# A change to a kernel

A Trainium2 kernel in raw Bass. Each change is traced through the code before it is run; then its result is given, and at the end why.

## The inputs

From the reference program:

~~~python
D_MODEL = 1024
BATCH = 1
SEQ = 2048
DEPTH = 1
DEC_BATCH = 8
DEC_SEQ = 1
PAST_LEN = 4096
PAGE_SIZE = 128
GLA_HEADS = 4
GLA_DV = D_MODEL // 2 // GLA_HEADS
GLA_DK = GLA_DV // 2
GLA_WIDTH = GLA_HEADS * GLA_DV
GLA_KWIDTH = GLA_HEADS * GLA_DK
GLA_RANK = 16
GLA_TAU = 16.0
GLA_CHUNK = 64
SWA_HEADS = 8
SWA_HD = 64
SWA_KV_HEADS = 2
SWA_GROUP = SWA_HEADS // SWA_KV_HEADS
SWA_WIDTH = SWA_HEADS * SWA_HD
SWA_KVWIDTH = SWA_KV_HEADS * SWA_HD
WINDOW = 128
MIX_WIDTH = GLA_WIDTH + SWA_WIDTH
EPS = 1e-6
NEG_INF = -1e30
SPLITS = (GLA_KWIDTH, GLA_KWIDTH, GLA_WIDTH, GLA_WIDTH, GLA_RANK,
          SWA_WIDTH, SWA_KVWIDTH, SWA_KVWIDTH, SWA_WIDTH)
IN_WIDTH = sum(SPLITS)
SPLIT_POINTS = [int(o) for o in np.cumsum(SPLITS)[:-1]]
kernel_name = "hymba_gla_swa_sink_step"
_drawn_inputs = setup_inputs
def setup_inputs(seed: int = 0) -> dict:
    key = jax.random.key(seed)
    ks = jax.random.split(key, 16)
    w_buf = min(WINDOW, PAST_LEN)
    f32 = jnp.float32
    return {
        "x_prompt": jax.random.normal(ks[0], (BATCH, SEQ, D_MODEL), f32),
        "x_sample": jax.random.normal(ks[1], (DEC_BATCH, DEC_SEQ, D_MODEL), f32),
        "state_gla": 0.5 * jax.random.normal(ks[2], (DEPTH, DEC_BATCH, GLA_HEADS, GLA_DK, GLA_DV), f32),
        "cache_win_k": jax.random.normal(ks[3], (DEPTH, DEC_BATCH, w_buf, SWA_KV_HEADS, SWA_HD), f32),
        "cache_win_v": jax.random.normal(ks[4], (DEPTH, DEC_BATCH, w_buf, SWA_KV_HEADS, SWA_HD), f32),
        "norm_in": 1.0 + 0.01 * jax.random.normal(ks[5], (DEPTH, D_MODEL), f32),
        "w_in": jax.random.normal(ks[6], (DEPTH, D_MODEL, IN_WIDTH), f32) * D_MODEL ** -0.5,
        "w_gate_up": jax.random.normal(ks[7], (DEPTH, GLA_RANK, GLA_KWIDTH), f32) * GLA_RANK ** -0.5,
        "b_gate": 0.1 * jax.random.normal(ks[8], (DEPTH, GLA_KWIDTH), f32),
        "gla_norm": 1.0 + 0.01 * jax.random.normal(ks[9], (DEPTH, GLA_DV), f32),
        "attn_sinks": 0.5 * jax.random.normal(ks[10], (DEPTH, SWA_HEADS), f32),
        "w_out": jax.random.normal(ks[11], (DEPTH, MIX_WIDTH, D_MODEL), f32) * MIX_WIDTH ** -0.5,
        "norm_f": 1.0 + 0.01 * jax.random.normal(ks[12], (D_MODEL,), f32),
    }
def setup_inputs(seed=0):
    import zlib
    import numpy as np
    out = dict(_drawn_inputs(seed))
    spreads = {}
    factors = {'norm_in': 3.645, 'gla_norm': 40.334, 'attn_sinks': 64.0, 'norm_f': 33.31}
    for name, (base, spread) in spreads.items():
        noise = np.random.default_rng([zlib.crc32(name.encode()), seed]).standard_normal(out[name].shape)
        drawn = base * np.exp(spread * noise) if base else spread * noise
        out[name] = __import__('jax').numpy.asarray(drawn.astype(out[name].dtype))
    for name, factor in factors.items():
        out[name] = (out[name] * factor).astype(out[name].dtype)
    return out
~~~

## The kernel

This version passes the check below. Parts that the changes do not touch are left out, as marked.

~~~python
from contextlib import ExitStack
import concourse.bass as bass
from concourse import mybir
F32 = mybir.dt.float32
F16 = mybir.dt.float16
BF16 = mybir.dt.bfloat16
I32 = mybir.dt.int32
ALU = mybir.AluOpType
ACT = mybir.ActivationFunctionType
AX = mybir.AxisListType
P = 128
D = 1024
DT = D // P
SEQ = 2048
NT = SEQ // P
# ... lines 16 to 18 left out
HG, DK, DV = 4, 64, 128
# ... lines 20 to 23 left out
GROUPS = [("gqk", 512), ("sq", 512), ("sklow", 272), ("gv", 512), ("gg", 512), ("sg", 512)]
COL = {}
# ... lines 26 to 29 left out
IN_W = _c
OUT_GROUPS = 2
# ... lines 32 to 37 left out
EXP_ONE = float(2 ** 23)
O_TOP = float(2 ** 14)
P_TOP = float(2 ** 14)
# ... lines 41 to 46 stand in the diff
WARM_UP = 24
S_LEVEL, S_STATE, S_LEAFK, S_INTER, S_LEAFQ = 0, 4, 5, 6, 7
class Tile:
    def __init__(self, off, j=None):
        self.off, self.j = off, j
        self.p = off % 2
# ... lines 53 to 58 left out
    def static(self):
# ... lines 60 to 68 left out
        self.sem, self.names = sem, names
    def at(self, name, t):
        return t.n * len(self.names) + (self.names.index(name) + 1)
    def wait(self, eng, name, t):
        if not (t.static and t.off < 0):
            eng.wait_ge(self.sem, self.at(name, t))
# ... lines 75 to 96 left out
def on_pe(n):
    return n in (0, NT - 1)
def bcast(ap, axis, n):
    ap = ap.unsqueeze(axis)
    shape = list(ap.shape)
    shape[axis] = n
    return ap.broadcast_to(shape)
def hymba_step_kernel(nc, xT_d, xq_d, xsT_d, xs_d, w_d, gin_d, gout_d, wgu_d, bg_d, sink_d, normf_d, normfT_d,
                      state_d, kcT_d, vc_d, sinks_s_d, ident_d, tri_d, lvl_d, leafscan_d, band_d, older_d, window_d,
                      y_d, ys_d, Sp_d, kp_d, vp_d, Ss_d, ksT_d, vs_d):
    with ExitStack() as ctx:
        def sb(name, shape, dt=F32):
            return ctx.enter_context(nc.sbuf_tensor(name, shape, dt))
        def sem(name):
            return ctx.enter_context(nc.semaphore(name))
# ... lines 112 to 146 left out
        PT = part(2 * 2 * 2 * P).bitcast(F16).rearrange("p (s m l h c) -> p s m l h c", s=2, m=2, l=2, h=2)
        assert at[0] == 4096
        EX = part(8 * FT * P).rearrange("p (s f c) -> p s f c", s=8, f=FT)
        PR = part(2 * 2 * P).rearrange("p (s h c) -> p s h c", s=2, h=2)
# ... lines 151 to 153 left out
        KST = part(HG * DK)
        k_last = part(P)
        assert at[0] <= 8192
# ... lines 157 to 163 stand in the diff
        band = sb("band_bf16", [P, 2, P], BF16)
        older = sb("older_key", [P, P])
        older16 = sb("older_slot", [P, P], F16)
# ... lines 167 to 193 left out
        amax = sb("row_max", [P, 4])
# ... lines 195 to 218 left out
        init = sem("init_done")
        scored = sem("score_scale")
        reader = {"bc": "dve", "gqk": "act", "sq": "dve", "sklow": "dve", "gv": "act", "gg": "act", "sg": "act"}
        pj_filled = [(u, n, reader[u]) for u, n in (
            ("bc", 0), ("sklow", 0), ("bc", 1), ("gqk", 0), ("sq", 0), ("sklow", 1), ("gv", 0), ("gqk", 1), ("sq", 1),
            ("gv", 1), ("gg", 0), ("sg", 0), ("gg", 1), ("sg", 1), ("bc", 2), ("gqk", 2))]
        for n in range(1, NT - 1):
            pj_filled += [(u, n + ahead, reader[u]) for u, ahead in (
                ("bc", 2), ("sq", 1), ("sklow", 1), ("gv", 1), ("gg", 1), ("sg", 1), ("gqk", 2))]
# ... lines 228 to 234 stand in the diff
                       [(u, n, "dve") for n in range(NT) for u in (
# ... lines 236 to 242 stand in the diff
                tr_filled += [("og0", n, "dve"), ("og1", n, "dve")]
        tr_filled += [("SU", NT - 1, "dve")]
        tr = Ring(banks[4:6], sem("turn_full"), {"act": sem("turn_freed_act"), "dve": sem("turn_freed_dve")}, tr_filled)
# ... lines 246 to 257 left out
        dve_g = Events(sem("dve_gla"), ["mz", "la", "lc", "scan", "D", "leaf", "Q", "QF", "L16"])
        pool_g = Events(sem("pool_gla"), ["leaf", "D"])
# ... lines 260 to 262 left out
        act_w = Events(sem("act_win"), ["p0", "p1", "p2", "p3", "es"])
        act_q = Events(sem("act_query_hi"), ["qh"])
        dve_k = Events(sem("dve_key_hi"), ["kh", "gh"])
        act_p = Events(sem("act_probs_hi"), ["h0", "h1", "h2", "h3"])
        dve_p = Events(sem("dve_probs"), ["k0", "k1", "k2", "k3"])
# ... lines 268 to 273 stand in the diff
                                        "gsc1", "isc", "hms", "hn0", "hn1", "hr", "y"])
        act_o = Events(sem("act_out"), ["oss", "oln", "oexp", "hi0", "hi1", "hss", "hln", "hexp"])
        kT_in = sem("sample_keys_in")
# ... lines 277 to 318 left out
        s_knew = sb("sample_k_new", [P, NS])
        s_vnew_t = sb("sample_v_new", [NS, P])
        s_vnew = s_vnew_t[:, :]
# ... lines 322 to 327 stand in the diff
            return (u // 2 * 2 + i) * KVH + u % 2
        def w_slice(g, w_in, w_out):
            if g < len(GROUPS):
                return w_in[:, :, COL[GROUPS[g][0]]:COL[GROUPS[g][0]] + GROUPS[g][1]]
            c = (g - len(GROUPS)) * D // OUT_GROUPS
            return w_out[:, :, c:c + D // OUT_GROUPS]
        def group_width(g):
            return GROUPS[g][1] if g < len(GROUPS) else D // OUT_GROUPS
# ... lines 336 to 356 left out
        def _(sp):
            def load_xT(t):
                n = t.tokens
                if not (t.static and t.off < 1):
                    dve_u.wait(sp, "lo", t + -1)
                if t.sample:
                    sp.dma_start(xT[:, :, 0:n], xsT_d).then_inc(xT_in, 16)
                else:
                    sp.dma_start(xT[:, :, :], xT_d[bass.ds(t.n, 1)].rearrange("a p d c -> (a p) d c")
                                 ).then_inc(xT_in, 16)
            def load_xq(t):
                n = t.tokens
                if not (t.static and t.off < 1):
                    act_u.wait(sp, "ssq", t + -1)
                src = xs_d if t.sample else xq_d[bass.ds(t.n, 1)].rearrange("a p c -> (a p) c")
                sp.dma_start(xq[0:n, :], src).then_inc(xq_in, 16)
            def load_w(i):
                g = PREP[i]
                n = group_width(g)
                off = DT * (COL[GROUPS[g][0]] if g < len(GROUPS) else IN_W + (g - len(GROUPS)) * D // OUT_GROUPS)
# ... lines 377 to 402 left out
            def store_y(t):
                dve_o.wait(sp, "y", t)
                sp.dma_start(y_d[bass.ds(t.n, 1)].rearrange("a p c -> (a p) c"), xres).then_inc(y_out, 16)
            def turn_rows(t):
                at_ring.wait_full(sp, "y1", t + -1)
                for l, (dst, ready) in enumerate(((ogT_hi, (act_o, "hi1")), (ogT_lo, (dve_o, "gsc1")))):
# ... lines 409 to 428 stand in the diff
                    dve_u.wait(sp, "lo", t + 2)
                    sp.dma_start(s_states_at[1], state_d[:, NS // 2:NS]).then_inc(state_in, 16)
                    pj.wait_full(sp, "sq", t + 2)
# ... lines 432 to 454 left out
            pj.wait_freed(sp, "kv3", s)
# ... lines 456 to 460 left out
            sp.wait_ge(y_out, 16 * NT)
            sp.wait_ge(tail_out, 16 * (HG + KVH + 1 + 4 + 1))
        @block.tensor
        def _(pe):
# ... lines 465 to 471 left out
            def bc(t):
                n = t.tokens
                pj.wait_free(pe, "bc", t)
                dve_u.wait(pe, "diag", t)
                nc.tensor.matmul(pj.bank("bc", t)[:, 0:n], ones[0:n, :].broadcast_to([n, P]), diag[0:n, 0:n],
                                 start=True, stop=True).then_inc(pj.full, 1)
# ... lines 478 to 522 left out
            def proj(t, name, d1=DT, between={}):
# ... lines 524 to 541 left out
            def scores(t, pair):
# ... lines 543 to 545 left out
                if pair == 0:
                    pj.wait_freed(pe, "sq", t)
                    pj.wait_freed(pe, "sklow", t)
                    if not (t.static and t.off == 0):
                        win_kept.wait(pe, "win", t + -1)
                for i in range(2):
                    for step, (lq, lk) in enumerate(((0, 0), (0, 1), (1, 0))):
                        for h, name in enumerate(units):
                            r = h * HD
                            mm = nc.tensor.matmul(at_ring.bank(name, t)[:, i * 2 * P:(i + 1) * 2 * P],
                                                  q16[r:r + HD, t.p, lq, 2 * pair + i, :], k16[r:r + HD, t.p, lk, :],
# ... lines 557 to 562 stand in the diff
                act_w.wait(pe, f"p{u}", t)
                bank = tr.bank(name, t)
                for i in range(2):
                    tp = nc.tensor.transpose(bank[:, i * P:i * P + P], PR[:, u % 2, i, :], ident[:, :])
                tp.then_inc(tr.full, 1)
            def values(t, u):
                if u == 0:
                    if t.static and t.off == 0:
                        pe.wait_ge(z_taken, 1)
                    else:
                        dve_o.wait(pe, "sg", t + -1)
                if u == 0:
                    dve_v.wait(pe, "vl", t)
                dve_p.wait(pe, f"k{u}", t)
# ... lines 577 to 583 left out
                mm.then_inc(pe_pv.sem, 1)
            def turn_low(t):
                tr.wait_free(pe, "glT", t)
                pj.wait_freed(pe, "sklow", t + 1)
                nc.tensor.transpose(tr.bank("glT", t).bitcast(F16)[0:STACK, 0:P], glow16[:, 1 - t.p, :],
                                    ident16[:, :]).then_inc(tr.full, 1)
# ... lines 590 to 609 left out
            def leaf_scores(t):
                for h in range(2):
                    at_ring.wait_free(pe, f"leaf{h}", t)
                dve_g.wait(pe, "leaf", t)
                for f in range(FT):
                    for h in range(2):
                        r = h * DK
                        mm = nc.tensor.matmul(at_ring.bank(f"leaf{h}", t)[:, f * P:f * P + P],
                                              EX[r:r + DK, S_LEAFK, f, :], QL[r:r + DK, f, :], start=True, stop=True)
                        if f == FT - 1:
                            mm.then_inc(at_ring.full, 1)
            def level_scores(t, name, l0):
                at_ring.wait_free(pe, name, t)
                dve_g.wait(pe, "QF", t)
                bank = at_ring.bank(name, t)
                for l in range(2):
                    for f in range(FT):
                        c = (l * FT + f) * P
                        mm = nc.tensor.matmul(bank[:, c:c + P], EX[:, l0 + l, f, :],
                                              QE[:, l0 + l, f].rearrange("p h c -> p (h c)"), start=True, stop=True)
                mm.then_inc(at_ring.full, 1)
            def turn_keys(t):
                tr.wait_free(pe, "KST", t)
                dve_g.wait(pe, "QF", t)
                for f in range(FT):
                    tp = nc.tensor.transpose(tr.bank("KST", t)[:, f * P:f * P + P], EX[:, S_STATE, f, :], ident[:, :])
                tp.then_inc(tr.full, 1)
            def gla_out(t):
                if not (t.static and t.off == 0):
                    dve_o.wait(pe, "gg", t + -1)
                    tr.wait_freed(pe, "SU", t + -1)
                at_ring.wait_freed(pe, "L2", t)
# ... lines 642 to 653 left out
            def state_update(t):
                tr.wait_free(pe, "SU", t)
                tr.wait_freed(pe, "KST", t)
# ... lines 657 to 662 left out
            def turn_out(t, g):
# ... lines 664 to 666 left out
                dve_o.wait(pe, f"gsc{g}", t)
# ... lines 668 to 672 left out
            def out_proj(t, g, d0=0, d1=DT):
# ... lines 674 to 711 left out
            def s_scores():
                bank = s_begin("sc")
                pj.wait_freed(pe, "sq", S)
# ... lines 715 to 729 left out
            def s_turn_probs():
                bank = s_begin("pT")
                after(pe, "dve_pn")
                nc.tensor.transpose(bank[:, 0:NS * 8], s_p, ident[0:NS * 8, 0:NS * 8]).then_inc(pj.full, 1)
            def s_values():
                bank = s_begin("pv")
                pj.wait_freed(pe, "pT", S)
# ... lines 737 to 745 left out
            def s_gv(d0, d1):
                if d0 == 0:
                    dve_o.wait(pe, "gg", S + -2)
# ... lines 749 to 751 left out
            def s_gla_out(b0, b1):
                bank = pj.bank("o", S)
                if b0 == 0:
                    s_begin("o")
                    pj.wait_freed(pe, "kv3", S)
# ... lines 757 to 804 left out
            proj(Tile(1), "gqk", between={0: [(bound, 6)], 1: [(gram, 7)], 2: [(bound, 7)]})
            pe.wait_ge(init, 1)
            scores(Tile(0), 0)
            proj(Tile(1), "sq", between={0: [(first_gate_up, ())]})
# ... lines 809 to 844 stand in the diff
                state_update(t)
                proj_rest(nxt, "gg", 3)
                if early:
                    proj(nxt, "sg", 5)
                    turn_out(t, 0)
                    turn_out(t, 1)
                    proj_rest(nxt, "sg", 5)
                    out_proj(t, 0, 0, 5)
# ... lines 853 to 888 left out
            values(t, 2)
            values(t, 3)
            turn_keys(t)
            proj(S, "sq")
            gla_out(t)
            s_outer(0)
            s_outer(1)
            s_scores()
# ... lines 897 to 913 stand in the diff
        def _(act):
            def square_rows(t):
# ... lines 916 to 918 left out
            def norm_rows(t):
# ... lines 920 to 923 left out
                nc.scalar.activation(s[:, 3:4], s[:, 2:3], ACT.Exp, scale=-0.5).then_inc(act_u.sem, 1)
            def split_u(t):
                n = t.tokens
                pj.wait_freed(act, "bc", t)
                if not (t.static and t.off < 2):
                    pj.wait_full(act, "sg", t + -2)
                nc.scalar.copy(u_hi[:, t.p, :, 0:n], xT[:, :, 0:n]).then_inc(act_u.sem, 1)
            def take_qk(t):
# ... lines 932 to 935 left out
                nc.scalar.activation(gk[:, t.p, :, 0:n], bank[:, 2:4, 0:n], ACT.Identity,
                                     scale=inv[:, 0:1]).then_inc(pj.freed["act"], 1)
            def take_sq(t):
                n = t.tokens
                pj.wait_full(act, "sq", t)
                bank = pj.bank("sq", t)[:, :].rearrange("p (f c) -> p f c", f=4)
                if t.sample:
                    after(act, "pool_qsz")
                    for h in range(KVH):
                        r = h * HD
                        q = nc.scalar.activation(s_qs[r:r + HD].rearrange("p (b c) -> p b c", b=NS)[
                            :, :, GRP * h:GRP * h + GRP], bank[r:r + HD, :, 0:n].rearrange("p f b -> p b f"),
                            ACT.Identity, scale=invq[r:r + HD, 1:2])
                    q.then_inc(pj.freed["act"], 1)
                else:
                    nc.scalar.activation(q16[:, t.p, 0], bank, ACT.Identity, scale=V_UNIT).then_inc(act_q.sem, 1)
            def take_gate(t, g):
                n, name = t.tokens, ("gg", "sg")[g]
                pj.wait_full(act, name, t)
                if g == 0 and t.n > 0:
# ... lines 956 to 962 stand in the diff
                pj.wait_full(act, "gv", t)
                nc.scalar.activation(gv[:, t.p, :], pj.bank("gv", t)[:, :], ACT.Identity, scale=inv[:, 3:4]
                                     ).then_inc(pj.freed["act"], 1)
            def take_low(t):
                tr.wait_full(act, "glT", t)
                nc.scalar.copy(glT16[:, :], tr.bank("glT", t).bitcast(F16)[0:STACK, 0:P]).then_inc(tr.freed["act"], 1)
            def first_take_low():
                act.wait_ge(low_turned, 1)
                nc.scalar.copy(glT16[:, :], accS[:, :].bitcast(F16)[0:STACK, 0:P]).then_inc(low_taken, 1)
            def log_gate(t):
# ... lines 973 to 978 left out
                nc.scalar.activation(EX[:, 1], EX[:, 1], ACT.Exp, scale=-1.0).then_inc(act_g.sem, 1)
                act_g.wait(act, "ez", t)
                nc.scalar.activation(EX[:, 1], EX[:, 1], ACT.Ln, bias=1.0).then_inc(act_g.sem, 1)
            def decays(t):
# ... lines 983 to 987 left out
                nc.scalar.activation(EX[:, S_LEAFQ], EX[:, S_LEAFQ], ACT.Exp, scale=1 / TAU).then_inc(act_g.sem, 1)
                pool_g.wait(act, "D", t)
                dve_g.wait(act, "D", t)
                nc.scalar.activation(EX[:, 0:5], EX[:, 0:5], ACT.Exp, scale=1 / TAU).then_inc(act_g.sem, 1)
            def probs(t, u):
                at_ring.wait_freed(act, f"s{u}", t)
                for i in range(2):
                    k = head(u, i)
                    e = nc.scalar.activation(PR[:, u % 2, i, :], PR[:, u % 2, i, :], ACT.Exp, scale=-1.0,
                                             bias=wst[:, 0, k:k + 1], accum_out=wst[:, 1, k:k + 1])
                e.then_inc(act_w.sem, 1)
            def probs_hi(t, u):
                tr.wait_full(act, f"pt{u}", t)
                if u >= 2:
                    pe_pv.wait(act, f"pv{u - 2}", t)
                elif not (t.static and t.off == 0):
# ... lines 1004 to 1009 stand in the diff
            def take_kst(t):
                tr.wait_full(act, "KST", t)
                nc.scalar.copy(KST[:, :], tr.bank("KST", t)[:, 0:2 * P]).then_inc(tr.freed["act"], 1)
            def head_norm(t):
# ... lines 1014 to 1019 left out
                dve_o.wait(act, "oms", t)
                nc.scalar.activation(ost[0:n, 2, :], ost[0:n, 1, :], ACT.Ln).then_inc(act_o.sem, 1)
                act_o.wait(act, "oln", t)
                nc.scalar.activation(ost[0:n, 3, :], ost[0:n, 2, :], ACT.Exp, scale=-0.5).then_inc(act_o.sem, 1)
            def take_out(t, g):
# ... lines 1025 to 1027 left out
                nc.scalar.copy(ogT_hi[:, 4 * g:4 * g + 4, 0:n], bank[:, :, 0:n]).then_inc(act_o.sem, 1)
            def split_out(t):
                dve_o.wait(act, "rscs", t)
# ... lines 1031 to 1039 left out
            def final_root(t):
                n = t.tokens
                dve_o.wait(act, "hms", t)
                nc.scalar.activation(hst[0:n, 2:3], hst[0:n, 1:2], ACT.Ln).then_inc(act_o.sem, 1)
                act_o.wait(act, "hln", t)
                nc.scalar.activation(hst[0:n, 3:4], hst[0:n, 2:3], ACT.Exp, scale=-0.5).then_inc(act_o.sem, 1)
# ... lines 1046 to 1108 left out
            for i in range(NG):
# ... lines 1110 to 1116 left out
                if i == 3:
                    take_sq(Tile(0))
                if i == 5:
                    first_take_low()
                    take_gv(Tile(0))
                if i == 6:
                    take_qk(Tile(1))
# ... lines 1124 to 1149 stand in the diff
                    take_gate(t, 1)
                    nc.scalar.preload_act_table_set(LOG_EXP_SET)
                else:
                    take_gv(nxt)
                take_kst(t)
                take_low(t)
                if early:
                    square_rows(t + 2)
                head_norm(t)
                log_gate(nxt)
                if early:
                    take_out(t, 0)
                    take_out(t, 1)
# ... lines 1163 to 1168 stand in the diff
                decays(nxt)
                if early:
                    split_u(t + 2)
# ... lines 1172 to 1211 left out
        def _(dve):
# ... lines 1213 to 1222 left out
            def mean_square(t):
                s = xst[0:t.tokens, t.p]
                act_u.wait(dve, "ssq", t)
                V.tensor_scalar(s[:, 1:2], s[:, 0:1], 1.0 / D, EPS, ALU.mult, ALU.add).then_inc(dve_u.sem, 1)
            def norm_x(t):
# ... lines 1228 to 1230 left out
                if not (t.static and t.off == 0):
                    pj.wait_full(dve, "bc", t + -1)
                V.tensor_scalar(diag[0:n, 0:n], ident[0:n, 0:n], s[:, 5:6], None, ALU.mult).then_inc(dve_u.sem, 1)
            def scale_u(t):
                n = t.tokens
                dve.wait_ge(xT_in, (t.n + 1) * 16)
                pj.wait_full(dve, "bc", t)
# ... lines 1238 to 1241 left out
            def split_u(t):
                n = t.tokens
                act_u.wait(dve, "hi", t)
                V.tensor_tensor(u_lo[:, t.p, :, 0:n], xT[:, :, 0:n], u_hi[:, t.p, :, 0:n],
                                ALU.subtract).then_inc(dve_u.sem, 1)
            def take_kv(t):
# ... lines 1248 to 1262 left out
                V.scalar_tensor_tensor(out=g[:, 32:32 + RANK], in0=low, scalar=V_UNIT, in1=g[:, 0:RANK],
                                       op0=ALU.mult, op1=ALU.subtract).then_inc(pj.freed["dve"], 1)
            def split_v(t):
# ... lines 1266 to 1268 left out
                V.tensor_tensor(vdiff[:, :], vf[:, 1 - t.p], vf[:, t.p], ALU.subtract).then_inc(dve_v.sem, 1)
# ... lines 1270 to 1273 left out
                V.tensor_tensor(v[:, 3], vdiff[:, :], v[:, 2], ALU.subtract).then_inc(dve_v.sem, 1)
            def take_sq(t):
                act_q.wait(dve, "qh", t)
                V.scalar_tensor_tensor(out=q16[:, t.p, 1], in0=pj.bank("sq", t)[:, :].rearrange(
                    "p (f c) -> p f c", f=GRP), scalar=V_UNIT, in1=q16[:, t.p, 0], op0=ALU.mult, op1=ALU.subtract
                                       ).then_inc(pj.freed["dve"], 1)
# ... lines 1280 to 1296 left out
            def sums(t):
                act_g.wait(dve, "l1", t)
                dve_g.wait(dve, "mz", t)
                V.tensor_tensor(EX[:, 2], EX[:, 2], EX[:, 1], ALU.subtract).then_inc(dve_g.sem, 1)
# ... lines 1301 to 1310 left out
                V.tensor_tensor(EX[:, S_STATE], bsum[:, :, P - 1:P].broadcast_to([P, FT, P]), bsum[:, :, :],
                                ALU.subtract).then_inc(dve_g.sem, 1)
            def factors(t):
                act_g.wait(dve, "leaf", t)
                V.tensor_tensor(QL, gq[:, t.p], EX[:, S_LEAFQ], ALU.mult)
                V.tensor_tensor(EX[:, S_LEAFK], EX[:, S_LEAFK], gk[:, t.p], ALU.mult).then_inc(dve_g.sem, 1)
                act_g.wait(dve, "E", t)
                for l, s in enumerate(LEVELS):
                    for h in range(2):
                        r = h * DK
                        late = lambda ap: ap.rearrange("p f (b c) -> p f b c", c=2 * s)[:, :, :, s:2 * s]
                        V.tensor_tensor(QE[r:r + DK, l, :, h, :].rearrange("p f (b c) -> p f b c", c=s),
                                        late(gq[r:r + DK, t.p]), late(EX[r:r + DK, l]), ALU.mult)
                V.tensor_tensor(EX[:, S_INTER], EX[:, S_INTER], gq[:, t.p], ALU.mult).then_inc(dve_g.sem, 1)
                dve_g.wait(dve, "Q", t)
                V.tensor_tensor(EX[:, 0:5], EX[:, 0:5], bcast(gk[:, t.p], 1, 5), ALU.mult).then_inc(dve_g.sem, 1)
            def assemble_leaves(t):
                for h in range(2):
                    at_ring.wait_full(dve, f"leaf{h}", t)
                    V.tensor_tensor(heads_of(h), at_ring.bank(f"leaf{h}", t)[:, 0:FT * P].rearrange(
                        "p (f c) -> p f c", f=FT), bcast(leafmask[:, :], 1, FT), ALU.mult
                                    ).then_inc(at_ring.freed["dve"], 1)
            def assemble_levels(t):
                at_ring.wait_freed(dve, "leaf1", t)
                at_ring.wait_full(dve, "L1", t)
# ... lines 1336 to 1339 left out
                at_ring.wait_freed(dve, "L1", t)
                at_ring.wait_full(dve, "L2", t)
                if not (t.static and t.off == 0):
                    pe_pv.wait(dve, "pv3", t + -1)
# ... lines 1344 to 1357 left out
            def update_state(t):
# ... lines 1359 to 1363 left out
                    up = V.scalar_tensor_tensor(out=s, in0=s, scalar=dec[r:r + DK, f:f + 1],
                                                in1=bank[r:r + DK, f * DV:f * DV + DV], op0=ALU.mult, op1=ALU.add)
# ... lines 1366 to 1374 stand in the diff
                V.tensor_copy(wst[:, 3, u:u + 1], nsink[:, u:u + 1])
                V.copy_predicated(bank[:, :, P:2 * P], bcast(older[:, :].bitcast(I32), 1, 2), bank[:, :, 0:P]
# ... lines 1377 to 1379 left out
                for i in range(2):
                    k = head(u, i)
                    m = V.tensor_tensor_reduce(PR[:, u % 2, i, :], bank[:, i, P:2 * P], band[:, first], nsig[:, :],
                                               nsink[:, k:k + 1], ALU.add, ALU.min, wst[:, 0, k:k + 1])
                m.then_inc(at_ring.freed["dve"], 1)
            def take_pt(t, u):
                act_p.wait(dve, f"h{u}", t)
                V.scalar_tensor_tensor(out=PT[:, u % 2, 0, 1], in0=tr.bank(f"pt{u}", t)[:, 0:2 * P].rearrange(
# ... lines 1388 to 1393 stand in the diff
            def sink_steps(t):
                at_ring.wait_freed(dve, "s3", t)
                V.tensor_tensor(wst[:, 2, :], wst[:, 0, :], sink[:, :], ALU.add).then_inc(dve_w.sem, 1)
            def denominators(t):
                act_w.wait(dve, "es", t)
                V.tensor_tensor(wst[:, 4, :], wst[:, 1, :], wst[:, 2, :], ALU.add).then_inc(dve_w.sem, 1)
                dve_w.wait(dve, "den", t)
                V.reciprocal(wst[:, 5, :], wst[:, 4, :]).then_inc(dve_w.sem, 1)
            def gate_window(t):
                n = t.tokens
                pool_w.wait(dve, "gs", t)
                pe_pv.wait(dve, "pv3", t)
                V.scalar_tensor_tensor(out=gates[0:n, 512:1024], in0=accS[0:n, :], scalar=vsc[0:n, :],
                                       in1=gates[0:n, 512:1024], op0=ALU.mult, op1=ALU.mult).then_inc(dve_o.sem, 1)
                dve_o.wait(dve, "sg", t)
                V.tensor_reduce(amax[0:n, 0:1], gates[0:n, 512:1024], AX.X, ALU.max, apply_absolute_value=True
                                ).then_inc(dve_o.sem, 1)
            def mean_heads(t):
                o = ost[0:t.tokens]
                act_o.wait(dve, "oss", t)
                V.tensor_scalar(o[:, 1, :], o[:, 0, :], 1.0 / DV, EPS, ALU.mult, ALU.add).then_inc(dve_o.sem, 1)
            def gate_gla(t):
# ... lines 1416 to 1420 left out
                for h in range(HG):
                    g = gates[0:n, h * DV:h * DV + DV]
                    gg = V.scalar_tensor_tensor(out=g, in0=accG[0:n, h * DV:h * DV + DV], scalar=o[:, 5, h:h + 1],
                                                in1=g, op0=ALU.mult, op1=ALU.mult)
                gg.then_inc(dve_o.sem, 1)
            def scale_rows(t):
                n = t.tokens
                a = amax[0:n]
                dve_o.wait(dve, "gg", t)
                V.tensor_reduce(a[:, 1:2], gates[0:n, 0:512], AX.X, ALU.max, apply_absolute_value=True
                                ).then_inc(dve_o.sem, 1)
                dve_o.wait(dve, "am", t)
                V.tensor_scalar(a[:, 2:3], a[:, 0:1], a[:, 1:2], 1e-30, ALU.max, ALU.max).then_inc(dve_o.sem, 1)
                dve_o.wait(dve, "amc", t)
                V.reciprocal(a[:, 3:4], a[:, 2:3]).then_inc(dve_o.sem, 1)
                dve_o.wait(dve, "rsc", t)
                V.tensor_scalar(a[:, 1:2], a[:, 3:4], O_TOP, None, ALU.mult).then_inc(dve_o.sem, 1)
                dve_o.wait(dve, "rscs", t)
                for g in range(2):
                    c = slice(g * 512, g * 512 + 512)
                    if on_pe(t.n):
                        V.tensor_scalar(gates[:, c], gates[:, c], a[:, 1:2], None, ALU.mult).then_inc(dve_o.sem, 1)
                    else:
                        act_o.wait(dve, f"hi{g}", t)
                        V.scalar_tensor_tensor(out=og_rows[:, 1, c], in0=gates[:, c], scalar=a[:, 1:2],
                                               in1=og_rows[:, 0, c], op0=ALU.mult, op1=ALU.subtract
                                               ).then_inc(dve_o.sem, 1)
                V.tensor_scalar(isc[0:n, :], inv[0:n, NG - 2:NG], a[:, 2:3], 1.0 / O_TOP, ALU.mult, ALU.mult
                                ).then_inc(dve_o.sem, 1)
            def take_out(t, g):
# ... lines 1451 to 1453 left out
                V.tensor_tensor(ogT_lo[:, 4 * g:4 * g + 4, 0:n], bank[:, :, 0:n], ogT_hi[:, 4 * g:4 * g + 4, 0:n],
                                ALU.subtract).then_inc(tr.freed["dve"], 1)
            def residual(t, groups=range(OUT_GROUPS)):
                n = t.tokens
                dve.wait_ge(xres_in, (t.n + 1) * 16)
                dve_o.wait(dve, "isc", t)
                for g in groups:
                    at_ring.wait_full(dve, f"y{g}", t)
                    x = xres[0:n, g * 512:g * 512 + 512]
                    V.scalar_tensor_tensor(out=x, in0=at_ring.bank(f"y{g}", t)[0:n, :], scalar=isc[0:n, g:g + 1],
                                           in1=x, op0=ALU.mult, op1=ALU.add).then_inc(at_ring.freed["dve"], 1)
            def final_mean(t):
                h = hst[0:t.tokens]
                act_o.wait(dve, "hss", t)
                V.tensor_scalar(h[:, 1:2], h[:, 0:1], 1.0 / D, EPS, ALU.mult, ALU.add).then_inc(dve_o.sem, 1)
            def final_scale(t):
# ... lines 1470 to 1473 left out
                V.scalar_tensor_tensor(out=xres[0:n, :], in0=xres[0:n, :], scalar=h[:, 5:6], in1=normf[0:n, :],
                                       op0=ALU.mult, op1=ALU.mult).then_inc(dve_o.sem, 1)
# ... lines 1476 to 1479 left out
            def power_steps(total, col, done, n0):
                half_exp, unscale, scale = (col[:, k:k + 1].bitcast(I32) for k in (1, 2, 3))
# ... lines 1482 to 1560 left out
            def s_take_probs():
                pj.wait_full(dve, "pT", S)
                s_freed(V.tensor_copy(s_pT, pj.bank("pT", S)[:, 0:8 * NS].rearrange("p (b h) -> p b h", b=NS)))
# ... lines 1564 to 1568 left out
                    g = V.tensor_tensor(s_og[r:r + HD, 4:8, :], pj.bank("pv", S)[r:r + HD, 0:8 * NS].rearrange(
                        "p (b h) -> p h b", b=NS)[:, GRP * h:GRP * h + GRP, :], s_gates[r:r + HD, 4:8, :], ALU.mult)
# ... lines 1571 to 1579 left out
                s_freed(V.tensor_scalar(s_on[:, 1, :], pj.bank("ss", S)[:, 0:NS * HG], 1.0 / DV, EPS, ALU.mult,
                                        ALU.add))
# ... lines 1582 to 1589 left out
            def s_split_out():
                after(dve, "dve_gg")
                pj.wait_freed(dve, "pv", S)
# ... lines 1593 to 1667 left out
            for i in range(3, NG):
# ... lines 1669 to 1692 left out
                if i == 3:
# ... lines 1694 to 1701 left out
                    V.tensor_scalar(nsink[:, :], sink[:, :], -1.0, None, ALU.mult).then_inc(init, 1)
            def body(t):
                nxt = t + 1
# ... lines 1705 to 1736 stand in the diff
                    mean_square(t + 2)
                gate_window(t)
                mean_heads(t)
# ... lines 1740 to 1742 left out
                if early:
                    take_out(t, 0)
                    take_out(t, 1)
                    norm_x(t + 2)
                sums(nxt)
# ... lines 1748 to 1756 stand in the diff
                    if t.n != NT - 2:
                        factors(nxt)
                    if t.n + 3 <= NT:
                        mean_square(t + 3)
                        norm_x(t + 3)
                    residual(t)
# ... lines 1763 to 1776 left out
            assemble_leaves(t)
# ... lines 1778 to 1789 left out
            s_states(1)
            s_row_max()
            take_out(t, 0)
# ... lines 1793 to 1806 stand in the diff
            residual(t, [1])
            final_mean(t)
            final_scale(t)
# ... lines 1810 to 1812 left out
        def _(pool):
            G = nc.gpsimd
            def differences(t):
                dve_g.wait(pool, "scan", t)
                b = lsum[:, :, :].rearrange("p f (b c) -> p (f b) c", c=LEAF)
                G.tensor_tensor(EX[:, S_LEAFQ].rearrange("p f (b c) -> p (f b) c", c=LEAF), b,
                                b[:, :, LEAF // 2 - 1:LEAF // 2].broadcast_to([P, FT * P // LEAF, LEAF]),
                                ALU.subtract).then_inc(pool_g.sem, 1)
# ... lines 1821 to 1823 left out
            def gates_over_sums(t):
                dve_w.wait(pool, "rden", t)
                pj.wait_freed(pool, "sg", t)
                g = gates[:, 512:1024].rearrange("p (h c) -> p h c", h=8)
                G.tensor_tensor(g, g, bcast(wst[:, 5, :], 2, HD), ALU.mult).then_inc(pool_w.sem, 1)
            def split_gate_weight():
# ... lines 1830 to 1838 left out
                G.tensor_tensor(wgu16[64:STACK, :], w, wgu16[64:STACK, :], ALU.subtract).then_inc(z_split, 1)
            split_gate_weight()
            pool.wait_ge(w_lo_done, NG)
            G.memset(QE, 0.0).then_inc(init, 1)
# ... lines 1843 to 1865 left out
            pool_w.wait(pool, "gs", Tile(NT - 1))
# ... lines 1867 to 1872 left out
            pj.wait_full(pool, "sq", S)
# ... lines 1874 to 1880 left out
def _columns():
    import numpy as np
    heads = np.concatenate([np.arange(HD) + HD * (GRP * kv + f) for f in range(GRP) for kv in range(KVH)])
    gq, gk, gv, gg, low, sq, sk, sv, sg = np.split(
# ... lines 1885 to 1959 left out
~~~

## The check

Each version is built for the chip and then run in the instruction-level simulator with its race detector on. The run must end, and the outputs must be finite and agree with the reference within bounds. A version can fail by a data race, a semaphore race, a deadlock, NaN or inf, wrong values, a read of memory that it has not written, or a refusal by the build. The simulator fills memory that was never written with NaN and refuses most reads of bytes that still belong to an earlier tile. The race detector takes semaphore waits and drains, with what follows from them, as order. Queue order serves between TensorE's matmuls and transposes, except in the row-tile case below; on another engine it does not order a compute instruction's write after an earlier compute instruction's read, whatever the distance. It also counts as data races, when nothing orders them, two engines on one PSUM bank and 32-partition quadrant, reads included; two matmuls from different row tiles of one tiling mode into one bank and quadrant; and two Pool instructions in which different Q7 cores both read or both write the same 16 partitions, the cores being counted from each operand's start partition. A wait on an engine's compute instruction covers its earlier compute instructions. Most reads of SBUF or PSUM bytes last written under another tensor's name are refused, padding included.

## Change 1, to the kernel above

~~~diff
--- before.py
+++ after.py
@@ -41,6 +41,7 @@
 V_UNIT = float(2.0 ** -15)
 SCORE_FLOOR = float(2.0 ** -60)
 LOG_EXP_SET = "natural_log_exp_and_others"
+SILU_SET = "silu_and_others"
 PREP = [2, 0, 1, 3, 4, 5, 6, 7]
 STAGE_OF = [2, 3, 1, 0, 2, 3, 1, 0]
 DVE_LEVELS = 2
@@ -157,7 +158,8 @@
         lsum = sb("decay_sum_leaf", [P, FT, P])
         ogT_hi = sb("ogT_hi", [P, DT, P], F16)
         ogT_lo = sb("ogT_lo", [P, DT, P], F16)
-        junk = sb("junk", [P, D], BF16)
+        junk = ogT_hi[:, :, :].rearrange("p d c -> p (d c)").bitcast(BF16)
+        pr16 = sb("win_p_rows_hi_lo", [P, 2, 2, 2, P], F16)
         glT = sb("g_lowT", [RANK, NS])
         glT16 = sb("g_lowT_hi_lo_hi", [STACK, P], F16)
         ident = sb("ident", [P, P])
@@ -228,7 +230,7 @@
         pj_filled += [(u, NT, who) for u, who in (
             ("kt", "act"), ("sklow", "act"), ("low", "act"), ("z", "dve"),
             ("gates", "act"), ("sq", "act"), ("kv0", "dve"), ("kv1", "dve"), ("sc", "act"),
-            ("kv2", "dve"), ("kv3", "dve"), ("pT", "dve"), ("o", "dve"), ("pv", "dve"), ("ss", "dve"),
+            ("kv2", "dve"), ("pT", "dve"), ("kv3", "dve"), ("o", "dve"), ("pv", "dve"), ("ss", "dve"),
             ("y", "dve"), ("hs", "dve"))]
         pj = Ring(banks[0:2], sem("proj_full"), {"act": sem("proj_freed_act"), "dve": sem("proj_freed_dve")}, pj_filled)
         at_ring = Ring(banks[2:4], sem("attn_full"), {"dve": sem("attn_freed_dve")},
@@ -236,7 +238,9 @@
                            "s0", "s1", "s2", "s3", "leaf0", "leaf1", "L1", "L2", "y0", "y1")])
         tr_filled = []
         for n in range(NT):
-            tr_filled += [(f"pt{u}", n, "dve") for u in range(4)] + [("KST", n, "act")]
+            if on_pe(n):
+                tr_filled += [(f"pt{u}", n, "dve") for u in range(4)]
+            tr_filled += [("KST", n, "act")]
             if n < NT - 1:
                 tr_filled += [("glT", n, "act"), ("z", n, "dve"), ("SU", n, "dve")]
             if on_pe(n):
@@ -268,6 +272,8 @@
         dve_v = Events(sem("dve_values"), ["vd", "vh", "vl"])
         v_last = sem("last_v")
         og_turned = sem("out_rows_turned")
+        pr_split = sem("probs_rows_split")
+        pr_turned = sem("probs_rows_turned")
         pe_pv = Events(sem("pe_pv"), ["pv0", "pv1", "pv2", "pv3"])
         pe_o = Events(sem("pe_gla_out"), ["o"])
         dve_o = Events(sem("dve_out"), ["sg", "amw", "oms", "on0", "on1", "orstd", "gg", "am", "amc", "rsc", "rscs", "gsc0",
@@ -322,6 +328,8 @@
         def after(eng, step):
             who, name = step.split("_")
             smp[who].wait(eng, name, Tile(0))
+        def prob_unit(t, u):
+            return 4 * (t.n - 1) + u + 1
         def s_state(b):
             return s_states_at[b // (NS // 2)][:, b % (NS // 2)]
         def head(u, i):
@@ -409,20 +417,32 @@
                     ready[0].wait(sp, ready[1], t)
                     sp.dma_start(dst[:, :, :], og_rows[:, l], transpose=True).then_inc(og_turned, 16)
                 sp.wait_ge(og_turned, 32 * t.n)
+            def turn_prob_rows(t, u):
+                if u >= 2:
+                    pe_pv.wait(sp, f"pv{u - 2}", t)
+                else:
+                    pe_pv.wait(sp, f"pv{u + 2}", t + -1)
+                sp.wait_ge(pr_split, prob_unit(t, u))
+                sp.dma_start(PT[:, u % 2, 0].rearrange("p l h c -> p (l h) c"),
+                             pr16[:, u % 2].rearrange("p l h c -> p (l h c)"), transpose=True).then_inc(pr_turned, 16)
             def body(t):
                 if t.n > 0:
+                    for u in range(4):
+                        turn_prob_rows(t, u)
                     store_y(t + -1)
                     sp.wait_ge(y_out, t.n * 16)
                 sp.dma_start(xres, xq_d[bass.ds(t.n, 1)].rearrange("a p c -> (a p) c")).then_inc(xres_in, 16)
                 if t.n == 0:
                     load_xT(t + 2)
                     load_xq(t + 2)
-                if t.n + 3 <= NT:
+                    load_xq(t + 3)
                     load_xT(t + 3)
-                if not on_pe(t.n):
+                else:
+                    if t.n + 3 <= NT:
+                        load_xT(t + 3)
                     turn_rows(t)
-                if t.n + 3 <= NT:
-                    load_xq(t + 3)
+                    if t.n + 3 <= NT:
+                        load_xq(t + 3)
                 if t.n == NT - 2:
                     act_u.wait(sp, "ssq", t + 2)
                     sp.dma_start(s_states_at[0], state_d[:, 0:NS // 2]).then_inc(state_in, 16)
@@ -557,6 +577,8 @@
                                                   start=step == 0, stop=step == 2)
                             if i == 1 and step == 2:
                                 mm.then_inc(at_ring.full, 1)
+            def first_scores(t):
+                scores(t, 0)
             def turn_probs(t, u):
                 name = f"pt{u}"
                 tr.wait_free(pe, name, t)
@@ -809,36 +831,40 @@
             def body(t):
                 nxt = t + 1
                 early = t.static and t.off == 0
-                if not early:
-                    scores(t, 0)
-                    bc(t + 2)
-                    proj(nxt, "sq")
-                turn_probs(t, 0)
-                turn_probs(t, 1)
-                scores(t, 1)
                 if early:
+                    turn_probs(t, 0)
+                    turn_probs(t, 1)
+                    scores(t, 1)
                     proj(nxt, "gv")
                     proj(t, "gg")
+                    values(t, 0)
+                    values(t, 1)
+                    leaf_scores(t)
+                    turn_probs(t, 2)
+                    turn_probs(t, 3)
+                    proj(t, "sg")
+                    values(t, 2)
+                    level_scores(t, "L1", 0)
+                    values(t, 3)
+                    level_scores(t, "L2", 2)
+                    turn_keys(t)
+                    turn_low(t)
                 else:
+                    bc(t + 2)
+                    proj(nxt, "sq", between={0: [(first_scores, t)]})
+                    scores(t, 1)
                     proj(nxt, "sklow")
                     proj(nxt, "gv", 4)
-                values(t, 0)
-                values(t, 1)
-                if early:
                     leaf_scores(t)
-                turn_probs(t, 2)
-                turn_probs(t, 3)
-                if early:
-                    proj(t, "sg")
-                else:
-                    leaf_scores(t)
+                    values(t, 0)
+                    values(t, 1)
                     proj_rest(nxt, "gv", 4)
-                values(t, 2)
-                level_scores(t, "L1", 0)
-                values(t, 3)
-                level_scores(t, "L2", 2)
-                turn_keys(t)
-                turn_low(t)
+                    level_scores(t, "L1", 0)
+                    level_scores(t, "L2", 2)
+                    turn_keys(t)
+                    turn_low(t)
+                    values(t, 2)
+                    values(t, 3)
                 proj(nxt, "gg", 3)
                 gate_up(t)
                 gla_out(t)
@@ -897,17 +923,18 @@
             turn_out(t, 0)
             turn_out(t, 1)
             s_outer(2)
+            out_proj(t, 0, 0, 3)
+            s_turn_probs()
+            out_proj(t, 0, 3, 4)
             s_outer(3)
             state_update(t)
-            out_proj(t, 0, 0, 4)
-            s_turn_probs()
             for k in range(4):
                 out_proj(t, 0, 4 + k, 5 + k)
                 s_gla_out(2 * k, 2 * k + 2)
             s_values()
-            out_proj(t, 1, 0, 2)
+            out_proj(t, 1, 0, 3)
             s_sum("ss", "dve_sq", s_on[:, 0, :])
-            out_proj(t, 1, 2)
+            out_proj(t, 1, 3)
             s_out_proj()
             s_sum("hs", "dve_hsum", s_hn[:, 0, :])
         @block.scalar
@@ -956,7 +983,9 @@
                     if on_pe(t.n - 1):
                         tr.wait_full(act, "og1", t + -1)
                     else:
-                        dve_o.wait(act, "gsc1", t + -1)
+                        dve_o.wait(act, "gsc0", t + -1)
+                if g == 1 and t.n > 0 and not on_pe(t.n - 1):
+                    dve_o.wait(act, "gsc1", t + -1)
                 nc.scalar.activation(gates[0:n, g * 512:g * 512 + 512], pj.bank(name, t)[0:n, :], ACT.Silu,
                                      scale=inv[0:n, 4 + g:5 + g]).then_inc(pj.freed["act"], 1)
             def take_gv(t):
@@ -1004,6 +1033,12 @@
                     pe_pv.wait(act, f"pv{u + 2}", t + -1)
                 nc.scalar.activation(PT[:, u % 2, 0, 0], tr.bank(f"pt{u}", t)[:, 0:2 * P].rearrange(
                     "p (h c) -> p h c", h=2), ACT.Identity, scale=P_TOP).then_inc(act_p.sem, 1)
+            def rows_hi(t, u):
+                if prob_unit(t, u) > 2:
+                    act.wait_ge(pr_turned, 16 * (prob_unit(t, u) - 2))
+                act_w.wait(act, f"p{u}", t)
+                nc.scalar.activation(pr16[:, u % 2, 0], PR[:, u % 2], ACT.Identity, scale=P_TOP
+                                     ).then_inc(act_p.sem, 1)
             def sink_term(t):
                 dve_w.wait(act, "esi", t)
                 nc.scalar.activation(wst[:, 2, :], wst[:, 2, :], ACT.Exp).then_inc(act_w.sem, 1)
@@ -1124,26 +1159,30 @@
             def body(t):
                 nxt = t + 1
                 early = t.static and t.off == 0
-                probs(t, 0)
-                probs(t, 1)
                 if early:
+                    probs(t, 0)
+                    probs(t, 1)
                     log_gate(t)
-                take_sq(nxt)
-                if early:
+                    take_sq(nxt)
                     act.wait_ge(w_lo_done, NG)
-                else:
-                    final_root(t + -1)
-                probs_hi(t, 0)
-                probs_hi(t, 1)
-                if not early:
-                    split_u(t + 2)
-                if early:
+                    probs_hi(t, 0)
+                    probs_hi(t, 1)
                     decays(t)
                     take_gv(nxt)
-                probs(t, 2)
-                probs(t, 3)
-                probs_hi(t, 2)
-                probs_hi(t, 3)
+                    probs(t, 2)
+                    probs(t, 3)
+                    probs_hi(t, 2)
+                    probs_hi(t, 3)
+                else:
+                    for u in range(2):
+                        probs(t, u)
+                        rows_hi(t, u)
+                    final_root(t + -1)
+                    take_sq(nxt)
+                    split_u(t + 2)
+                    for u in range(2, 4):
+                        probs(t, u)
+                        rows_hi(t, u)
                 sink_term(t)
                 if early:
                     take_gate(t, 0)
@@ -1163,6 +1202,7 @@
                     norm_rows(t + 2)
                 else:
                     split_out(t)
+                    nc.scalar.preload_act_table_set(SILU_SET)
                 take_gate(nxt, 0)
                 take_gate(nxt, 1)
                 nc.scalar.preload_act_table_set(LOG_EXP_SET)
@@ -1366,9 +1406,9 @@
                 up.then_inc(tr.freed["dve"], 1)
             def row_max(t, u):
                 at_ring.wait_full(dve, f"s{u}", t)
-                if u >= 2:
+                if u >= 2 and on_pe(t.n):
                     tr.wait_full(dve, f"pt{u - 2}", t)
-                elif not (t.static and t.off == 0):
+                elif u < 2 and t.n > 0 and on_pe(t.n - 1):
                     tr.wait_full(dve, f"pt{u + 2}", t + -1)
                 first = 1 if t.static and t.off == 0 else 0
                 bank = at_ring.bank(f"s{u}", t)[:, :].rearrange("p (h c) -> p h c", h=2)
@@ -1388,6 +1428,15 @@
                     "p (h c) -> p h c", h=2), scalar=P_TOP, in1=PT[:, u % 2, 0, 0], op0=ALU.mult, op1=ALU.subtract
                                        ).then_inc(tr.freed["dve"], 1)
                 tr.wait_freed(dve, f"pt{u}", t)
+                V.tensor_tensor(PT[:, u % 2, 1].rearrange("p l h c -> p (l h) c"),
+                                PT[:, u % 2, 0].rearrange("p l h c -> p (l h) c"), bcast(older16[:, :], 1, 4),
+                                ALU.mult).then_inc(dve_p.sem, 1)
+            def rows_lo(t, u):
+                act_p.wait(dve, f"h{u}", t)
+                V.scalar_tensor_tensor(out=pr16[:, u % 2, 1], in0=PR[:, u % 2], scalar=P_TOP, in1=pr16[:, u % 2, 0],
+                                       op0=ALU.mult, op1=ALU.subtract).then_inc(pr_split, 1)
+            def mask_older(t, u):
+                dve.wait_ge(pr_turned, 16 * prob_unit(t, u))
                 V.tensor_tensor(PT[:, u % 2, 1].rearrange("p l h c -> p (l h) c"),
                                 PT[:, u % 2, 0].rearrange("p l h c -> p (l h) c"), bcast(older16[:, :], 1, 4),
                                 ALU.mult).then_inc(dve_p.sem, 1)
@@ -1705,32 +1754,40 @@
                 early = t.static and t.off == 0
                 if early:
                     sums(t)
+                    take_sq(nxt)
+                    take_pt(t, 0)
+                    take_pt(t, 1)
+                    row_max(t, 2)
+                    row_max(t, 3)
+                    sink_steps(t)
+                    dve.wait_ge(init, 2)
+                    factors(t)
+                    take_pt(t, 2)
+                    take_pt(t, 3)
+                    assemble_leaves(t)
+                    denominators(t)
                 else:
                     row_max(t, 0)
                     row_max(t, 1)
                     final_mean(t + -1)
+                    rows_lo(t, 0)
+                    rows_lo(t, 1)
                     scale_u(t + 2)
-                take_sq(nxt)
-                take_pt(t, 0)
-                take_pt(t, 1)
-                row_max(t, 2)
-                row_max(t, 3)
-                if early:
-                    sink_steps(t)
-                else:
+                    take_sq(nxt)
+                    row_max(t, 2)
+                    row_max(t, 3)
+                    mask_older(t, 0)
+                    mask_older(t, 1)
+                    rows_lo(t, 2)
+                    rows_lo(t, 3)
                     split_u(t + 2)
                     final_scale(t + -1)
-                if early:
-                    dve.wait_ge(init, 2)
-                    factors(t)
-                take_pt(t, 2)
-                if not early:
                     take_kv(nxt)
-                take_pt(t, 3)
-                assemble_leaves(t)
-                if not early:
+                    assemble_leaves(t)
                     sink_steps(t)
-                denominators(t)
+                    denominators(t)
+                    mask_older(t, 2)
+                    mask_older(t, 3)
                 assemble_levels(t)
                 take_z(t)
                 if early:
@@ -1748,9 +1805,9 @@
                 if early:
                     scale_u(t + 2)
                     split_u(t + 2)
+                    factors(nxt)
                     residual(t)
                     mean_square(t + 3)
-                    factors(nxt)
                     norm_x(t + 3)
                 else:
                     split_v(nxt)
@@ -1793,14 +1850,14 @@
             take_out(t, 1)
             s_normalise()
             s_states(2)
+            s_take_probs()
             s_states(3)
             update_state(t)
             V.tensor_scalar(vdiff[:, :], vf[:, t.p, :], inv[:, 2:3], 1.0 / V_UNIT, ALU.mult, ALU.mult
                             ).then_inc(v_last, 1)
-            s_take_probs()
-            residual(t, [0])
             s_squares()
             s_gate_window()
+            residual(t, [0])
             s_mean_squares()
             s_gate_gla()
             s_split_out()
~~~

### Trace

1. Hunks, in order.
   - `SILU_SET` is a new constant.
   - `junk` becomes a bf16 view of `ogT_hi`. `pr16` is new: [P,2,2,2,P] F16, 2 KiB per partition, replacing the old 2 KiB `junk`.
   - `pj_filled` moves `pT` ahead of `kv3`.
   - `tr_filled` keeps `pt0..3` only for tiles 0 and 15.
   - Semaphores `pr_split` and `pr_turned` are new, with `prob_unit`.
   - SP gains `turn_prob_rows`, four per tile, and reorders its loads.
   - PE gains `first_scores`, a new steady body and a new tail order.
   - ACT relaxes the gate wait, adds `rows_hi`, and splits its body.
   - DVE changes the waits in `row_max`, adds `rows_lo` and `mask_older`, reorders its body and the tail.

2. Ring `pj` at the tail. PE now issues `s_outer(2)`, `s_turn_probs`, `s_outer(3)`, that is kv2, pT, kv3. DVE takes `s_states(2)`, `s_take_probs`, `s_states(3)`. List, filler and reader agree. `dve_pn` presumably comes from `s_normalise`, which stands before `s_states(2)`. No cycle here.

3. Ring `tr`. For a middle tile PE fills KST (`turn_keys`), glT (`turn_low`), z, SU, and no `pt`. The list says the same. Tile 15 still lists pt0..3 and follows `turn_probs`.

4. Event counts. `rows_hi` increments `act_p` once per unit, and `mask_older` increments `dve_p` once per unit, in order k0..k3. With `at = n*4 + idx + 1`, tile 1 gives h0 = 5 and k0 = 5, following tile 0's four. `prob_unit(1,0)` = 1, and the last middle unit (14,3) is 56. `pr_split` gains one per `rows_lo`, all on DVE, so its counts match.

5. PR slots. `row_max(t,2)` writes PR slot 0, which `rows_lo(t,0)` read earlier on DVE. Does anything order that write, now that the `tr` wait is gone? `copy_predicated` writes columns P..2P of the bank, and `tensor_tensor_reduce` reads those columns on the same engine. The Trainium skill's Vector page says such a read is unsafe without a semaphore. The lines between (1377 to 1379) are left out; a wait there on the copy's own increment would cover `rows_lo` as well. The ACT readers of PR are covered by `act_p.wait(dve, f"h{u}", t)` inside `rows_lo`. No finding rests on this.

6. Deadlock in the steady body, tile 1.
   - DVE: row_max 0,1, rows_lo 0,1, scale_u, take_sq, row_max 2,3, then mask_older 0,1.
   - SP: turn(1,0) needs pv2 of tile 0 and `pr_split` 1; turn(1,1) needs pv3 and 2.
   - PE: `values(t,0)` needs k0, after leaf scores.
   - SP: turn(1,2) needs pv0(1) and `pr_split` 3. `rows_lo(1,2)` needs h2, and `rows_hi(1,2)` needs `pr_turned` 16.
   - DVE's `mask_older(t,2)` comes after `assemble_leaves`, so `level_scores` finds its banks free before `values(t,2)`.
   - SP holds `store_y(t-1)` back until the four turns are issued; nothing before them needs y.
   The chain ends.

7. The transpose operands. pr16[:, s] is [128, 512] two-byte SBUF, going to [128, 4, 128] in SBUF, issued from SP. `turn_rows` also issues from SP, so there is one transposing stream. The partition count is a multiple of 16. Legal. Index order (l h c) agrees on both sides.

8. Who meets the waits on `pr_turned`? SP runs `for u in range(4): turn_prob_rows(t, u)`. Each ends `.then_inc(pr_turned, 16)` and SP never waits on `pr_turned`. At tile 1, turn(1,0) issues after `pr_split` ≥ 1 and turn(1,1) after `pr_split` ≥ 2. DVE issues `rows_lo(1,0)` and `rows_lo(1,1)` back to back. `rows_lo(1,1)` waits only for h1, and `rows_hi(1,1)` has unit 2, so `if prob_unit(t, u) > 2` skips its wait. Nothing makes turn(1,1) follow the completion of turn(1,0). Both are in flight, adding up to 32.

9. The consumer: `mask_older(1,0)` does `dve.wait_ge(pr_turned, 16)`, meant for the first transfer alone. The Trainium skill's DMA page says a DMA's 16 is made of increments from separately finishing engines. With two transfers on one semaphore, the later one's early increments can fill the earlier one's count; completion is not first-in first-out per issuing engine. So 16 can be met by a mixture while PT slot 0 is still partly unwritten.
   `rows_hi(1,2)` has the same form: `pr_turned` ≥ 16 before overwriting pr16 slot 0, which turn(1,0) may still be reading. In a middle tile, t = 7, units 25 and 26 repeat it with targets 400 and 416.

10. Does an earlier wait narrow this? turn(t,1) waits `pv3` of t-1, and turn(t,0) waits `pv2` of t-1; both concern PE work of the previous tile. turn(t,2) waits for `pr_split` of its unit, which `rows_lo(t,2)` raises only after `mask_older(t,1)` has waited for the total of the first two, so at most two are out together. Two are enough. By contrast `turn_rows` issues two on `og_turned` but waits for the total, `32 * t.n`, before going on, and `y_out` is drained each trip. The new semaphore has no such drain.

11. `junk` over `ogT_hi`. `ogT_hi` for tile t is filled by the DMA in `turn_rows(t)` and read by `out_proj(t)`. In the steady body DVE places `mean_square(t + 3)`, which waits for "ssq" of t+3, before `residual(t)`. So ACT squares tile t+3 without `residual(t)` having run. SP's `load_xq(t + 3)` after `turn_rows(t)` puts that after the DMA write, but the printed lines show nothing putting it after the PE reads. Whether `square_rows` writes `junk` stands in left-out lines 916 to 918. This is a serious risk of a data race, undecided on what is printed.

12. The remaining places. Gate 0 waits gsc0 (t-1) and gate 1 waits gsc1 (t-1), each covering its own half of `gates`; DVE reached them through hi0 and hi1. PT slots: the DMA write waits for the pv of two units earlier, and that matmul followed the k event, so DVE's reads are covered as well. Tail `residual(t, [0])` moves later while y0 sits in its own bank. These hold.

13. Weighing. The printed lines show a wait on `pr_turned` that increments of two outstanding transfers can meet, at the first middle tile, on ordinary schedules. The `junk` overlay comes later in the same tile and depends on unseen lines. A checker that took one queue's transfers as completing in order would let the first go. The forecast is a semaphore race on `pr_turned`, met at tile 1 by the waits for 16.

Verdict before the run: it fails with a semaphore race (chance of passing: 30 in 100).

### Result

The version failed with a semaphore race.

~~~text
SemaphoreRace: Activation (I-9977) waits for semaphore $159 probs_rows_turned >= 16, which can be met by SP (I-109) (incremented it to 16) and also by SP (I-112) (incremented it to 32): on hardware the wait may pass after either.
~~~

## Trying a fix

Steps 8 and 9 found this fault. The Activation wait for 16 is that of `rows_hi(1,2)`; SP I-109 and I-112 fit `turn_prob_rows(1,0)` and `(1,1)`, whose increments share `probs_rows_turned`. A repair can use one count per slot, for the waits in both `rows_hi` and `mask_older`, and keep both transfers in flight.

~~~diff
--- before.py
+++ after.py
@@ -274,5 +274,5 @@
         og_turned = sem("out_rows_turned")
         pr_split = sem("probs_rows_split")
-        pr_turned = sem("probs_rows_turned")
+        pr_turned = [sem("probs_rows_turned_even"), sem("probs_rows_turned_odd")]
         pe_pv = Events(sem("pe_pv"), ["pv0", "pv1", "pv2", "pv3"])
         pe_o = Events(sem("pe_gla_out"), ["o"])
@@ -331,4 +331,6 @@
         def prob_unit(t, u):
             return 4 * (t.n - 1) + u + 1
+        def slot_turns(t, u):
+            return 2 * (t.n - 1) + u // 2 + 1
         def s_state(b):
             return s_states_at[b // (NS // 2)][:, b % (NS // 2)]
@@ -425,5 +427,6 @@
                 sp.wait_ge(pr_split, prob_unit(t, u))
                 sp.dma_start(PT[:, u % 2, 0].rearrange("p l h c -> p (l h) c"),
-                             pr16[:, u % 2].rearrange("p l h c -> p (l h c)"), transpose=True).then_inc(pr_turned, 16)
+                             pr16[:, u % 2].rearrange("p l h c -> p (l h c)"), transpose=True
+                             ).then_inc(pr_turned[u % 2], 16)
             def body(t):
                 if t.n > 0:
@@ -1036,5 +1039,5 @@
             def rows_hi(t, u):
                 if prob_unit(t, u) > 2:
-                    act.wait_ge(pr_turned, 16 * (prob_unit(t, u) - 2))
+                    act.wait_ge(pr_turned[u % 2], 16 * (slot_turns(t, u) - 1))
                 act_w.wait(act, f"p{u}", t)
                 nc.scalar.activation(pr16[:, u % 2, 0], PR[:, u % 2], ACT.Identity, scale=P_TOP
@@ -1437,5 +1440,5 @@
                                        op0=ALU.mult, op1=ALU.subtract).then_inc(pr_split, 1)
             def mask_older(t, u):
-                dve.wait_ge(pr_turned, 16 * prob_unit(t, u))
+                dve.wait_ge(pr_turned[u % 2], 16 * slot_turns(t, u))
                 V.tensor_tensor(PT[:, u % 2, 1].rearrange("p l h c -> p (l h) c"),
                                 PT[:, u % 2, 0].rearrange("p l h c -> p (l h) c"), bcast(older16[:, :], 1, 4),
~~~

Each slot now counts 1, 2, 3 and so on: units 0 and 2 give 1 and 2 at tile 1. The next transfer of a slot waits for `pv0` or `pv2` (`pv1` or `pv3`), which follows `mask_older`'s wait, so only one per semaphore is outstanding. One more semaphore is used and no SBUF. The overlay of `junk` on `ogT_hi`, undecided in step 11, may show a data race next; it is the main risk. Chance of passing: 62 in 100.

The patched version passed the check.

The run confirms that one semaphore per slot clears the report, in the simulator only; the patched version was not run on a chip. The patch cures the fault: two transposes may still be in flight, and it gives up only one semaphore. Both waits were changed in a single run, so neither hunk is proven alone. The data race that the forecast feared from `junk` over `ogT_hi` was not reported.

## Why change 1 failed

The rule is in the message and on the Trainium skill's DMA page: two DMAs in flight on one semaphore can fill each other's count, so of the waits on that semaphore only one for their total says that either has landed. By that page a chip could be harmed too, with `pr16` overwritten while it is read or `PT` read before it has landed (not run). Before the change each unit went through a PE transpose and the `tr` ring, whose fills PE completes in order.

The trace in hindsight. The forecast of a semaphore race was right, and steps 8 and 9 decided it. Step 10's limit of two holds, since `mask_older(1, 1)` waits for 32 before `rows_lo(1, 2)` lets the third transfer be issued. One clause of step 9 is false: of its two targets at tile 7, 400 repeats the fault and 416 does not. The waits for 416 ask for the total of units 25 and 26, and unit 27 is issued only after `mask_older(7, 1)` has seen 416, so its increments are ordered after those that the waits counted. Step 11's doubt over `junk` rested on left-out lines; the patched version keeps that overlay and the check reported no race there, which settles it for the simulator only. Steps 2 (`dve_pn`) and 5 (the columns between the copy and the reduce) also rested on unseen lines, and the patched version passed with both.

To carry over. When DMAs share a semaphore, check for each wait whether the increments of a DMA that it does not count are ordered after the wait, or after the increments that it counts. If neither holds, give DMAs that can be in flight together separate semaphores, wait for their total, or issue the later one only after the earlier one's full count has been waited for.
